# A change to a kernel

A Trainium2 kernel in raw Bass. Each change is traced through the code before it is run; then its result is given, and at the end why.

## The inputs

From the reference program:

~~~python
D_MODEL = 2048
BATCH = 1
SEQ = 128
DEPTH = 1
DEC_BATCH = 1
DEC_SEQ = 512
PAST_LEN = 128
GRID_W = 64
HEAD_DIM = 128
N_DIFF_HEADS = 8
DIFF_QK_DIM = HEAD_DIM // 2
N_GQA_HEADS = 8
N_GQA_KV_HEADS = 2
GQA_GROUP = N_GQA_HEADS // N_GQA_KV_HEADS
MIX_WIDTH = (N_DIFF_HEADS + N_GQA_HEADS) * HEAD_DIM
DIFF_QK_W = N_DIFF_HEADS * 2 * DIFF_QK_DIM
DIFF_V_W = N_DIFF_HEADS * HEAD_DIM
GQA_Q_W = N_GQA_HEADS * HEAD_DIM
GQA_KV_W = N_GQA_KV_HEADS * HEAD_DIM
IN_PROJ_W = 2 * DIFF_QK_W + DIFF_V_W + GQA_Q_W + 2 * GQA_KV_W
N_EXPERTS = 16
CAPACITY_FACTOR = 2
D_EXPERT = D_MODEL // 2
Q_BLOCK = 128
ROPE_THETA = 10000.0
NORM_EPS = 1e-6
N_MOD = 6
kernel_name = "hybrid_diff_gqa_ec_diffusion_step"
~~~

The reference program's inputs, by name, type and shape:

~~~text
x_prompt: float32 [1, 128, 2048]
x_sample: float32 [1, 512, 2048]
c: float32 [1, 2048]
cache_diff_k: float32 [1, 1, 128, 8, 2, 64]
cache_diff_v: float32 [1, 1, 128, 8, 128]
cache_gqa_k: float32 [1, 1, 128, 2, 128]
cache_gqa_v: float32 [1, 1, 128, 2, 128]
c_ctx: float32 [2048]
norm1_g: float32 [1, 2048]
norm2_g: float32 [1, 2048]
w_mod: float32 [1, 2048, 12288]
b_mod: float32 [1, 12288]
w_in: float32 [1, 2048, 4608]
w_out: float32 [1, 2048, 2048]
diff_lambda_q1: float32 [1, 64]
diff_lambda_k1: float32 [1, 64]
diff_lambda_q2: float32 [1, 64]
diff_lambda_k2: float32 [1, 64]
diff_subln_g: float32 [1, 128]
gqa_q_norm_g: float32 [1, 128]
gqa_k_norm_g: float32 [1, 128]
w_router: float32 [1, 2048, 16]
w_expert_gate: float32 [1, 16, 2048, 1024]
w_expert_up: float32 [1, 16, 2048, 1024]
w_expert_down: float32 [1, 16, 1024, 2048]
final_norm_g: float32 [2048]
~~~

## The kernel

This version passes the check below. Parts that the changes do not touch are left out, as marked.

~~~python
import math
from contextlib import ExitStack
import numpy as np
import concourse.bass as bass
from concourse import mybir
from concourse.alu_op_type import AluOpType as ALU
F32 = mybir.dt.float32
F32R = mybir.dt.float32r
BF16 = mybir.dt.bfloat16
U32 = mybir.dt.uint32
ACT = mybir.ActivationFunctionType
AX = mybir.AxisListType.X
P = 128
D = 2048
KC = D // P
LAT, CTX = 512, 128
TOK = LAT + CTX
NT = TOK // P
TL = LAT // P
PAST = 128
NB = 512
HD = 128
DH, GH, KVH = 8, 8, 2
HEADS = DH + GH
# ... lines 25 to 27 left out
NE = 16
DE = 1024
CL, CX = 2 * LAT // NE, 2 * CTX // NE
CAP = CL + CX
# ... lines 32 to 34 left out
DQ = HD // 2
SLOT = 2048
HALF = 1024
RING_A, RING_B, RING_M, RING_O = 4, 2, 2, 4
PLACES = 8
HI_B = 3
HI_D = 3
# ... lines 42 to 44 left out
ROW_PAD = 16
# ... lines 46 to 84 left out
    at, after = {}, []
# ... lines 86 to 186 left out
def build(nc, a, rope, outs):
# ... lines 188 to 191 left out
    with ctx:
        def sb(name, shape, dt=F32):
            return ctx.enter_context(nc.sbuf_tensor(name, shape, dt))
        def sem(name):
            return ctx.enter_context(nc.semaphore(name))
        acc_d = nc.dram_tensor("acc_d", [TOK, D], F32, kind="Internal").ap()
        x1_d = nc.dram_tensor("x1_d", [TOK, D], F32, kind="Internal").ap()
        rstd_d = nc.dram_tensor("rstd_d", [TOK, ROW_PAD], F32, kind="Internal").ap()
# ... lines 200 to 202 left out
        H0 = 0
        L0 = H0 + KC * TOK
        Q0 = L0 + KC * TOK
        K0 = Q0 + HEADS * TOK
        R0 = K0 + (DH + KVH) * (TOK + PAST)
        W0 = R0 + RING_B * SLOT
# ... lines 209 to 221 left out
        OUT_AT = [R0, R0 + SLOT, K0 + HI_D * HALF, K0 + HI_D * HALF + SLOT]
        E_LAST = W0 + 7040
        E_AT = [E_LAST, R0, L0, R0 + SLOT, L0 + SLOT, K0 + HI_D * HALF, L0 + 2 * SLOT, K0 + HI_D * HALF + SLOT,
                L0 + 3 * SLOT, L0 + 4 * SLOT, K0, Q0 + 4 * SLOT]
        assert len(E_AT) == RING_E and E_LAST + SLOT == END and K0 + SLOT <= OUT_AT[2] and OUT_AT[3] + SLOT <= R0
        parts_B = rounded_views("B", [("x_hi", H0, KC, TOK), ("x_lo", L0, KC, TOK), ("w_lo", R0, RING_B, SLOT),
                                      ("w_hi", W0, HI_B, HALF)])
        parts_D = rounded_views("D", [("oT_hi", H0, HEADS, TOK), ("oT_lo", L0, HEADS, TOK), ("w_hi", K0, HI_D, HALF),
                                      ("w_lo2", OUT_AT[2], 1, SLOT), ("w_lo3", OUT_AT[3], 1, SLOT),
                                      ("w_lo0", OUT_AT[0], 1, SLOT), ("w_lo1", OUT_AT[1], 1, SLOT)])
        arena = sb("arena", [P, END])
        def at(off, *dims):
            v = arena[:, off:off + int(np.prod(dims))]
            if len(dims) == 2:
                v = v.rearrange("p (a b) -> p a b", a=dims[0])
            elif len(dims) == 3:
                v = v.rearrange("p (a b c) -> p a b c", a=dims[0], b=dims[1])
            elif len(dims) == 4:
                v = v.rearrange("p (a b c d) -> p a b c d", a=dims[0], b=dims[1], c=dims[2])
            return v
        xrows = at(Q0, NT, D)
        xT = at(L0, KC, TOK)
        junkA = at(W0, D)
        vrows = at(H0 + RING_A * SLOT, P)[0:32, :]
        brows = at(H0 + RING_A * SLOT + 128, P)[0:96, :]
        lamv = at(K0 + (DH + KVH - 1) * (TOK + PAST), 2, 2, DQ)
        prows = at(H0 + RING_A * SLOT + 256, 2 * P)[0:24, :]
        cdk_rows = at(H0 + RING_A * SLOT + 512, DH * HD)
        cgk_rows = at(H0 + RING_A * SLOT + 1536, KVH * HD)
        grows = at(H0 + RING_A * SLOT + 1792, P)[0:33, :]
        macs = at(Q0, 2, D)
        assert 2 * D <= DH * TOK
        qT = at(Q0, HEADS, TOK)
        kT = at(K0, DH + KVH, TOK + PAST)
        V = at(H0, NT + 1, VW)
        assert (NT + 1) * VW == 12 * TOK
        ropeK = at(M0 + RING_M * SLOT, TL, 2, HD)
# ... lines 259 to 265 left out
        E = at(W0, 2, 2, TOK)
        PT = at(W0 + 2560, 2, TOK)
        orows = [at(W0 + 3840, HEADS, HD), at(H0 + 12 * TOK, HEADS, HD),
                 at(W0 + 6912, HEADS, HD)]
        assert 12 * TOK + HEADS * HD <= KC * TOK and W0 + 6912 + HEADS * HD <= END
        osq = at(W0 + 5888, DH * HD)
        oT = at(L0, HEADS, TOK)
        x1 = at(Q0, NT, D)
        G1 = at(W0, 2, D)
        gtmp = at(W0 + 4096, NB)
        LATE_BUF = [E_LAST, E_LAST + NB, K0 + HI_D * HALF + 2 * SLOT]
        assert LATE_BUF[2] + NB <= R0
        late_acc = at(E_LAST + 2 * NB, 2, NB)
        g2rows = at(LATE_BUF[2], P)[0:2 * KC]
        junkD = at(W0 + 4608, NB // 2).bitcast(BF16)
        wr = at(W0 + 4864, KC, NE)
        wrm = at(W0 + 5120, 2, KC, NE)
        logit = at(W0 + 5632, NT, NE)
        aff = at(W0 + 5712, NT, NE)
        x1T = at(W0 + 5792, 2, 4 * P)
        assert W0 + 5792 + 8 * P <= E_LAST
        oT_hi, oT_lo = [parts_D["oT_hi"][i] for i in HI_AT], parts_D["oT_lo"]
        xs = at(H0, D + ROW_PAD)
        xsP = at(W0 + 4096, D)
# ... lines 290 to 299 stand in the diff
        G2 = at(W0 + 2048, D)
        fgB = at(W0, D)
        junkF = at(R0, D)
        finals = [x1[:, t, :] for t in range(TL)] + [at(E_AT[0], D)]
        ident = sb("ident", [P, P])
        vecT = sb("vecT", [P, 65])
        sublnT = sb("sublnT", [P, 1])
        bmodT = sb("bmodT", [P, 96])
# ... lines 308 to 331 left out
        rstdP = sb("rstdP", [P, NT, ROW_PAD])
        cst2 = sb("cst2", [2, 2 * NE])
        ones = at(W0 + 6816, P)[0:2]
        cstB = sb("cstB", [P, 2, NE])
        lmax = sb("lmax", [P, NT])
        affT = at(W0, TOK)[0:NE, :]
        vals = at(W0 + TOK, CAP)[0:NE, :]
        idx = at(W0 + TOK + CAP, CAP)[0:NE, :].bitcast(U32)
        idxf = at(W0 + TOK + 2 * CAP, CAP)[0:NE, :]
        g2T = sb("g2T", [P, 2, KC])
        gateC = sb("gateC", [CAP, NE])
        idxC = sb("idxC", [CAP, NE + 1], U32)
        gcol = sb("gcol", [CAP, 1])
        ssf = sb("ssf", [P, NT])
        ssr, rrow = ms2[0:CAP, 0:2], ms2[0:CAP, 2:3]
        rf = sb("rf", [P, NT])
        ps = ctx.enter_context(nc.psum_tensor("ps", [P, 8 * 512], F32))
        def bank(i, n=1):
            return ps[:, 512 * i:512 * (i + n)]
        c_in = sem("c_in")
        mod_landed = [sem(f"mod_landed{i}") for i in range(PLACES + RING_M)]
        w_landed = [sem(f"w_landed{i}") for i in range(RING_B)]
        out_landed = [sem(f"out_landed{i}") for i in range(RING_O)]
        mod_used = sem("mod_used")
        mod_done = sem("mod_done")
        mac_done = [sem(f"mac_done{v}") for v in range(2)]
        pick_ready = sem("pick_ready")
# ... lines 359 to 367 stand in the diff
        w_hi_ready = sem("w_hi_ready")
        w_lo_ready = sem("w_lo_ready")
        x_hi_ready = sem("x_hi_ready")
        x_lo_ready = sem("x_lo_ready")
        out_used = sem("out_used")
        xlanded = [sem(f"xlanded{i}") for i in range(RING_E)]
# ... lines 374 to 428 left out
        x1_squared = sem("x1_squared")
        rt_done = sem("rt_done")
# ... lines 431 to 449 left out
        gathered = sem("gathered")
        xs_scaled = sem("xs_scaled")
        t1_done = sem("t1_done")
# ... lines 453 to 481 left out
        def by_pairs(v):
            return v.rearrange("q (i p r) -> q i r p", p=P, r=2)
# ... lines 484 to 536 left out
        def unit(u):
# ... lines 538 to 540 left out
            scale = (DQ if j < DH else HD) ** -0.5
# ... lines 542 to 575 left out
        def _(sp):
# ... lines 577 to 604 left out
            def chunk_e(e, j):
                s = slot_e(j)
                if j < 16:
                    src = (wg_v, wu_v)[j % 2][bass.ds(e, 1), j // 2].rearrange("e p m -> (e p) m")
                    sp.dma_start(at(s, D), src).then_inc(xlanded[j % RING_E], 16)
                else:
                    src = wd_v[bass.ds(e, 1), j - 16].rearrange("e p n -> (e p) n")
                    sp.dma_start(at(s, D), src).then_inc(xlanded[j % RING_E], 16)
# ... lines 613 to 620 left out
            for cols, src in ((slice(DH * HD, VW), gv_d), (slice(0, NB), dv_d)):
                sp.dma_start(V[:, 0:TL, cols], src[0:LAT, :].rearrange("(t p) c -> p t c", p=P)).then_inc(v_in, 16)
                sp.dma_start(V[:, NT, cols], src[LAT:TOK, :]).then_inc(v_in, 16)
# ... lines 624 to 631 left out
            for t in range(NT):
                sp.dma_start(x1[:, t, :], x_dram(t)).then_inc(x_in[t], 16)
# ... lines 634 to 645 left out
            sp.wait_ge(rt_done, 4 * NT)
            sp.wait_ge(x1_squared, 4 * NT)
# ... lines 648 to 672 left out
        def _(pe):
# ... lines 674 to 678 left out
            for step in STEPS:
# ... lines 680 to 705 left out
                elif kind == "cols":
                    pe.wait_ge(mod_copied, step[1] + 1)
                    b = xp_bank(transposes_before(step))
                    for g in range(4):
                        cols = mstage[:, P * g:P * (g + 1)] if step[1] < 4 else by_pairs(mstage)[:, g // 2, g % 2, :]
# ... lines 711 to 778 left out
            def four_scored(u):
                _, _, comps, _, _, _ = unit(u)
                qs, ks = slice(P * TL, P * NT), slice(LAT + PAST, LAT + PAST + CTX)
                for i, j in enumerate(four_heads(u)):
                    for c in range(comps):
                        rows = slice(0, HD) if comps == 1 else slice(DQ * c, DQ * (c + 1))
# ... lines 785 to 787 left out
            def scores(u):
# ... lines 789 to 801 left out
                for n, (c, lo, hi) in enumerate(parts):
                    if n == 3:
                        pe.wait_ge(tail_scored, TAILS[u])
                    rows = slice(0, HD) if comps == 1 else slice(DQ * c, DQ * (c + 1))
# ... lines 806 to 877 left out
            def raw_transposes(n, t):
# ... lines 879 to 882 left out
                rows = by_pairs(x1[:, t, NB * n:NB * (n + 1)])
                for c in range(4):
                    mm = pe.transpose(bank(5 + i % 2)[:, P * c:P * (c + 1)], rows[:, c // 2, c % 2, :], ident[:, :])
                mm.then_inc(rt_done, 1)
# ... lines 887 to 896 left out
            for i in range(32):
# ... lines 898 to 921 left out
                if i in LATE_SUM_AT:
                    q = LATE_SUM_AT[i]
                    for v in range(2):
                        pe.wait_ge(late_done[v], KC * (q + 1))
                    for v in range(2):
                        for c in range(4):
                            col = 256 + KC * v + 4 * q + c
                            mm = pe.matmul(bank(7)[:, col:col + 1], late_acc[:, v, P * c:P * (c + 1)], pick[:, 0, 0:1],
# ... lines 930 to 936 stand in the diff
                    pe.wait_ge(wr_in, 16)
                    for k in range(KC):
                        mm = pe.matmul(bank(5)[0:2, 0:NE], modT[:, 3, :, k], wr[:, k, :], start=(k == 0), stop=(k == KC - 1))
                    mm.then_inc(cst_done, 1)
                if i == 6:
                    pe.wait_ge(cst_taken, 1)
                    pe.matmul(bank(6)[:, 0:2 * NE], ones[:, :], cst2[:, :], start=True, stop=True).then_inc(cst_done, 1)
                if n > 0 and 1 <= h <= NT:
                    if n == 1 and h == 1:
                        pe.wait_ge(router_w, 2)
                        pe.wait_ge(cst_taken, 2)
                    raw_transposes(n - 1, h - 1)
# ... lines 949 to 955 stand in the diff
                router(*turn.pop(0))
            while turn:
                router(*turn.pop(0))
            pe.wait_ge(out_taken, 4 * NT)
            pe.wait_ge(route_ready, 2)
# ... lines 961 to 964 left out
            pe.transpose(bank(3)[0:CAP, 0:NE], vals[:, :], ident[0:NE, 0:NE])
            pe.transpose(bank(3)[0:CAP, NE:2 * NE], idxf[:, :], ident[0:NE, 0:NE])
            pe.transpose(bank(3)[0:CX, 2 * NE:3 * NE], idxf[:, CL:CAP], ident[0:NE, 0:NE]).then_inc(route_turned, 1)
            pe.wait_ge(cols_ready, 1)
            def gathered_transposes(first):
                for k in range(KC):
                    if first and k % 6 == 0:
                        pe.wait_ge(xs_scaled, k // 6 + 1)
                    mm = pe.transpose(bank((3, 7, 4)[k // 6])[:, CAP * (k % 6):CAP * (k % 6 + 1)],
                                      xsP[0:CAP, P * k:P * (k + 1)], ident[0:CAP, 0:CAP])
                    if first and k in (5, 11):
                        mm.then_inc(t1_done, 1)
                mm.then_inc(t1_done, 1)
            def landed(e, j):
                pe.wait_ge(xlanded[j % RING_E], e * (16 * (XCH // RING_E)) + 16 * (j // RING_E + 1))
            def latent_round(b, rows, w_pair, start, stop):
                for q in range(4):
                    mm = pe.matmul(bank(b)[32 * q:32 * q + 32, :], rows[:, 32 * (q % 2):32 * (q % 2) + 32], w_pair[q // 2],
                                   start=start, stop=stop, skip_group_check=True)
                return mm
            def context_round(b, rows, w_four, start, stop):
                for q in range(4):
                    mm = pe.matmul(bank(b)[32 * q:32 * q + 32, :], rows, w_four[q], start=start, stop=stop,
# ... lines 988 to 1012 left out
            with pe.Fori(0, NE) as e:
                for i in range(6):
# ... lines 1015 to 1019 left out
                    if i == 3:
                        pe.wait_ge(xs_scaled, e + 4)
# ... lines 1022 to 1061 left out
        def _(act):
            was_taken(act, 0)
            act.activation(ctmp[:, :], vecT[:, 0:32], ACT.Exp, scale=-1.0).then_inc(silu_exp, 1)
# ... lines 1065 to 1067 left out
            def block_out(b):
# ... lines 1069 to 1072 left out
                for t in range(NT):
                    act.wait_ge(proj_done, NT * o + t + 1)
                    if b == 5:
                        act.activation(V[:, t if t < TL else NT, NB:2 * NB], bank(t), ACT.Copy).then_inc(proj_taken, 1)
                        continue
                    if former:
                        act.wait_ge(xp_done, transposes_before(("rows", former[-1], t)) + 1)
# ... lines 1080 to 1083 left out
                    act.activation(prow[:, t, :], bank(t), ACT.Copy).then_inc(proj_taken, 1)
# ... lines 1085 to 1090 left out
            for step in STEPS:
# ... lines 1092 to 1107 left out
                elif kind == "modcopy":
                    mi = step[1]
                    act.wait_ge(mod_done, mi + 1)
                    if mi > 0 and GROUPS[mi - 1] != 2:
                        act.wait_ge(xp_done, transposes_before(("cols", mi - 1)) + 1)
                    elif mi > 0:
                        act.wait_ge(mod_stored, 64)
                    act.activation(mstage, bank(5), ACT.Copy).then_inc(mod_copied, 1)
                elif kind == "split":
# ... lines 1117 to 1121 left out
                    act.activation(w_hi, raw, ACT.Copy).then_inc(w_hi_ready, 1)
                elif kind == "xsplit":
# ... lines 1124 to 1126 left out
                    for dst in (parts_B["x_hi"][k], xT[:, k, :]):
                        for v, cols in ((0, slice(0, LAT)), (1, slice(LAT, TOK))):
                            ins = act.activation(dst[:, cols], xT[:, k, cols], ACT.Identity, bias=modT[:, 0, v, k:k + 1],
                                                 scale=A1[:, v, k:k + 1])
# ... lines 1131 to 1133 left out
                elif kind == "rows":
# ... lines 1135 to 1137 left out
                    if blk in (0, 1):
                        dst = qT[:, 4 * blk:4 * blk + 4, P * t:P * (t + 1)]
                    elif blk in (6, 7):
                        dst = qT[:, DH + 4 * (blk - 6):DH + 4 * (blk - 5), P * t:P * (t + 1)]
                    else:
                        col = P * t if t < TL else LAT + PAST
                        dst = kT[:, 4 * (blk - 2):4 * (blk - 1), col:col + P] if blk < 4 else kT[:, DH:DH + KVH, col:col + P]
# ... lines 1145 to 1147 left out
                elif kind == "cache":
# ... lines 1149 to 1151 left out
                    act.activation(kT[:, h0:h0 + n, LAT:LAT + PAST], b[:, 0:n * HD].rearrange("p (h t) -> p h t", h=n),
                                   ACT.Copy).then_inc(xp_taken[i % 2], 1)
            def exps(u):
                t, j, comps, keys, _, scale = unit(u)
# ... lines 1156 to 1158 left out
                if is_four(u):
                    act.activation(four_probs(u), four_probs(u), ACT.Exp, scale=scale).then_inc(exp_done, 1)
# ... lines 1161 to 1166 left out
            def take_ot(i, b):
# ... lines 1168 to 1170 left out
                dst = oT[:, 4 * at_:4 * at_ + 4, P * t:P * (t + 1)]
                src = b.rearrange("p (h t) -> p h t", h=4)
                if r < 2:
                    act.activation(dst, src, ACT.Copy, scale=sublnT[:, 0:1]).then_inc(ot_taken, 1)
                else:
                    act.activation(dst, src, ACT.Copy).then_inc(ot_taken, 1)
            def take_diff(u):
# ... lines 1178 to 1185 left out
                else:
                    act.activation(orow_of(t)[:, j, :], O_ps, ACT.Copy, scale=rsum[:, u % 4, 0:1]).then_inc(diff_taken, 1)
            def high_out(i):
# ... lines 1189 to 1193 left out
                act.activation(w_hi, raw, ACT.Copy).then_inc(wo_hi, 1)
            def high_head(e):
                act.activation(oT_hi[e][:, :], oT[:, e, :], ACT.Copy).then_inc(o_hi, 1)
            exps(0)
            for u in range(UNITS):
# ... lines 1199 to 1208 left out
                ins = act.activation(PT[:, u % 2, 0:min(keys, LAT)], four_ps[:, 0:min(keys, LAT)], ACT.Copy)
                if keys > LAT:
                    ins = act.activation(PT[:, u % 2, LAT:keys], fifth_ps[:, 0:keys - LAT], ACT.Copy)
# ... lines 1212 to 1236 left out
            def squares(n, tiles):
                for t in tiles:
                    i = NT * n + t
                    act.wait_ge(x1_done, i + 1)
                    if i > 0:
                        act.wait_ge(x1_squared, i)
                    act.activation(junkD, x1[:, t, NB * n:NB * (n + 1)], ACT.Square,
                                   accum_out=ss2[:, t, n:n + 1]).then_inc(x1_squared, 1)
            def take_raw(i):
                act.wait_ge(rt_done, i + 1)
                if i >= 2:
                    act.wait_ge(logits_done, i - 1)
                act.activation(x1T[:, i % 2, :], bank(5 + i % 2), ACT.Copy).then_inc(rt_taken, 1)
            def store_rows(n):
                cols = slice(NB * n, NB * (n + 1))
                for dst in (x1_d, acc_d):
                    act.dma_start(dst[:, cols].rearrange("(t p) n -> p t n", p=P), x1[:, :, cols]).then_inc(early_stored, 16)
# ... lines 1254 to 1266 left out
            act.activation(aff[:, :, :], logit[:, :, :], ACT.Exp).then_inc(lexp_done, 1)
            act.wait_ge(r_spread, 1)
            for t in range(NT):
                act.dma_start(rstd_d[P * t:P * (t + 1), :], rstdP[:, t, :]).then_inc(r_stored, 16)
            act.wait_ge(g2_stored, 16)
# ... lines 1272 to 1280 stand in the diff
            act.dma_start(fgB, final_g.partition_broadcast(P)).then_inc(fg_in, 16)
            act.sem_inc(y_taken, 1)
            def final_squares(t):
                act.wait_ge(x_in[t], 48)
                if t > 0:
                    act.wait_ge(f_squared, t)
                act.activation(junkF, finals[t], ACT.Square, accum_out=ssf[:, t:t + 1]).then_inc(f_squared, 1)
            for e in range(NE):
                if e + 1 < NE:
                    scale_gathered(e + 1, slice(0, D))
                else:
                    act.sem_inc(xs_scaled, 1)
                act.wait_ge(lat_done, e + 1)
                act.activation(sgL, bank(0), ACT.Silu).then_inc(sig_done, 1)
                act.wait_ge(ht_done, 2 * e + 1)
                act.activation(hTL.rearrange("p b h c -> p (b h c)"), bank(3), ACT.Copy).then_inc(hT_ready, 1)
                act.wait_ge(xused, e * XCH + 16)
                act.activation(sgC[0:2 * CXP, :], bank(2)[2 * CXP:4 * CXP, :], ACT.Silu).then_inc(sig_done, 1)
                act.wait_ge(ht_done, 2 * e + 2)
                act.activation(hTC.rearrange("p b h c -> p (b h c)"), bank(7)[:, 0:8 * CXP], ACT.Copy).then_inc(hT_ready, 1)
# ... lines 1301 to 1306 left out
                for n in range(2):
                    act.activation(xrow_out[CL:CAP, NB * n:NB * (n + 1)], bank(6)[CXP * n:CXP * n + CX, :], ACT.Copy)
                act.wait_ge(xused, e * XCH + 24)
                act.activation(xrow_out[0:CL, 0:2 * NB], bank(4, 2)[0:CL, :], ACT.Copy).then_inc(half_taken, 1)
                act.activation(xrow_out[0:CL, 2 * NB:4 * NB], bank(4, 2)[CL:2 * CL, :], ACT.Copy).then_inc(y_taken, 1)
            for t in range(3, NT):
                final_squares(t)
            for h in range(2):
                act.wait_ge(rows_ready, NE + h)
                act.wait_ge(f_squared, NT + h)
                act.activation(junkF[0:CAP, 0:2 * NB], xrow_out[0:CAP, 2 * NB * h:2 * NB * (h + 1)], ACT.Square,
                               accum_out=ssr[:, h:h + 1]).then_inc(f_squared, 1)
        @block.gpsimd
        def _(pool):
# ... lines 1321 to 1332 left out
            pool.dma_start(prows[8:24, :], b_mod[0:1, 3 * D:5 * D].rearrange("o (i m) -> (o i) m", m=2 * P))\
# ... lines 1334 to 1343 left out
            def mod_chunk(n):
# ... lines 1345 to 1347 left out
                pool.dma_start(at(where, D), w_mod_v[k, :, m * D:(m + 1) * D]).then_inc(mod_landed[s], 16)
# ... lines 1349 to 1357 left out
            for v in range(2):
                pool.dma_start(mod_d[0, v:v + 1, :], b_mod[0:1, 2 * D:3 * D]).then_inc(bias_in, 16)
            dk_v = new_dk.rearrange("b o t h c d -> (b o t) (h c d)")
            for step in STEPS:
# ... lines 1362 to 1364 left out
                elif kind == "modcopy" and GROUPS[step[1]] == 2:
                    pool.wait_ge(bias_in, 32)
                    pool.wait_ge(mod_copied, step[1] + 1)
                    for r in range(4):
                        pool.dma_start(mod_d[0, :, NB * r:NB * (r + 1)],
                                       mstage[32 * r:32 * r + 2, :], accum_op=ALU.add).then_inc(mod_stored, 16)
# ... lines 1371 to 1375 left out
                elif kind == "shape" and step[1] in KEY_BLOCKS and step[2] == TL:
                    b = step[1]
                    if b == 8:
                        pool.wait_ge(roped, ROPED.index((8, TL)) + 1)
                        dst, src = new_gk.rearrange("b o t h d -> (b o t) (h d)"), prow[:, TL, 0:KVH * HD]
                    else:
                        pool.wait_ge(proj_taken, proj_count(b, TL))
                        dst, src = dk_v[:, (b - 2) * NB:(b - 1) * NB], prow[:, TL, :]
                    pool.dma_start(dst, src).then_inc(k_out, 16)
# ... lines 1385 to 1395 left out
            def late_load(j):
# ... lines 1397 to 1400 left out
                pool.dma_start(at(LATE_BUF[j % 3], NB), w_mod_v[k, :, 5 * D + NB * q:5 * D + NB * (q + 1)])\
                    .then_inc(late_landed[j % 3], 16)
            pool.wait_ge(scored, UNITS)
            late = 0
            for n in range(3):
                upto = 3 + sum(c for i, c in LATE_AT.items() if i < 8 * (n + 1))
# ... lines 1407 to 1413 stand in the diff
                pool.wait_ge(x1_done, NT * 3 + t + 1)
                for dst, stored in ((x1_d, raw_stored), (acc_d, acc_stored)):
                    pool.dma_start(dst[P * t:P * (t + 1), cols], x1[:, t, cols]).then_inc(stored, 16)
            pool.wait_ge(ms2_ready, 1)
            power(rstd2[:, :], ms2[:, :], NT, rstd2_ready)
            pool.wait_ge(cols_ready, 1)
# ... lines 1420 to 1422 left out
            pool.wait_ge(r_stored, 16 * NT)
            def gather(e):
                for cols, rows in ((slice(0, D), x1_d), (slice(D, D + ROW_PAD), rstd_d)):
                    pool.indirect_dma_start(xs[0:CAP, cols], None, rows[:, :],
                                            bass.IndirectOffsetOnAxis(ap=idxC[:, e:e + 1], axis=0)).then_inc(gathered, 16)
# ... lines 1428 to 1437 stand in the diff
                pool.indirect_dma_start(acc_d[:, :], bass.IndirectOffsetOnAxis(ap=idxC[:, e:e + 1], axis=0),
                                        xrow_out[0:CAP, :], None, compute_op=ALU.add).then_inc(scattered, 16)
                pool.wait_ge(scattered, 16 * (e + 1))
                pool.sem_inc(row_free, 1)
            pool.wait_ge(xs_scaled, NE + 2)
            pool.indirect_dma_start(xs[0:CAP, 0:D], None, acc_d[:, :],
                                    bass.IndirectOffsetOnAxis(ap=idxC[:, NE - 1:NE], axis=0)).then_inc(gathered, 16)
# ... lines 1445 to 1448 left out
            pool.tensor_tensor(rrow, ssr[:, 0:1], mhalf[0:CAP, 0:1], ALU.pow).then_inc(frstd_ready, 1)
            pool.wait_ge(rows_ready, NE + 2)
            pool.wait_ge(y_out, 16 * NT)
            pool.indirect_dma_start(y_sample[0], bass.IndirectOffsetOnAxis(ap=idxC[0:CL, NE - 1:NE], axis=0),
                                    xrow_out[0:CL, :], None).then_inc(scattered, 16)
            pool.indirect_dma_start(y_prompt[0], bass.IndirectOffsetOnAxis(ap=idxC[0:CX, NE:NE + 1], axis=0),
                                    xrow_out[CL:CAP, :], None).then_inc(scattered, 16)
            pool.wait_ge(scattered, 16 * (NE + 1))
        @block.vector
        def _(dve):
# ... lines 1459 to 1463 left out
            def bc(v, n, axis=1):
                shape = list(v.shape)
                shape.insert(axis, n)
                return v.unsqueeze(axis).broadcast_to(shape)
# ... lines 1468 to 1472 left out
            def mean_squares(b):
                W, h = (KVH * HD, KVH) if b == 8 else (NB, NB // HD)
                for t in range(NT):
# ... lines 1476 to 1480 left out
                    ins = dve.tensor_reduce(ssg[:, t, 0:h], rz[:, 0:W].rearrange("p (h d) -> p h d", h=h), AX, ALU.add)
                    link(ins)
                dve.tensor_scalar(ssg[:, :, 0:h], ssg[:, :, 0:h], 1.0 / HD, EPS, ALU.mult, ALU.add).then_inc(rowms_ready, 1)
            def shape_rows(b, t):
# ... lines 1485 to 1490 left out
                if b >= 6:
# ... lines 1492 to 1495 left out
                    link(dve.tensor_tensor(v3, v3, bc(rg[:, t, 0:h], HD, 2), ALU.mult))
                    if t == TL:
                        dve.tensor_tensor(v3, v3, bc(gains[:, 1 if b == 8 else 0, :], h), ALU.mult).then_inc(roped, 1)
# ... lines 1499 to 1506 left out
                dve.tensor_tensor(y3, vv, bc(tab[:, 0, :], grp), ALU.mult)
                for hf in range(2):
# ... lines 1509 to 1511 left out
                    ins = dve.tensor_tensor(half(rz[:, 0:W], hf), half(v, 1 - hf), bc(s, grp), ALU.mult)
                link(ins)
                dve.tensor_tensor(v, ry[:, 0:W], rz[:, 0:W], ALU.add).then_inc(roped, 1)
# ... lines 1515 to 1544 left out
            for step in STEPS:
# ... lines 1546 to 1562 left out
                elif kind == "xn":
                    t = step[1]
                    dve.wait_ge(x_squared, t + 1)
                    dve.tensor_scalar(ssx[:, t:t + 1], ssx[:, t:t + 1], 1.0 / D, EPS, ALU.mult, ALU.add).then_inc(ms_ready, 1)
# ... lines 1567 to 1580 left out
                elif kind == "bmod":
                    i = transposes_before(step)
                    b = take(i)
                    dve.tensor_copy(bmodT[:, :], b[:, 0:96]).then_inc(xp_taken[i % 2], 1)
# ... lines 1585 to 1593 left out
                elif kind == "lam":
                    link(dve.tensor_tensor(lamv[:, 0], lamv[:, 0], lamv[:, 1], ALU.mult))
                    dve.tensor_reduce(lams[:, :], lamv[:, 0], AX, ALU.add).then_inc(lam_sum, 1)
# ... lines 1597 to 1643 left out
            def maxima(u):
                t, j, comps, keys, _, scale = unit(u)
# ... lines 1646 to 1654 left out
                dve.tensor_scalar(nmax[:, u % 4, 0:comps], mx[:, 0:comps], -scale, None, ALU.mult).then_inc(max_done, 1)
# ... lines 1656 to 1659 left out
            def four_combine(u):
                probs = four_probs(u)
                _, total, inverse, factor = four_stats(u)
# ... lines 1663 to 1672 left out
                dve.tensor_tensor(probs[:, 0:4, :], probs[:, 0:4, :], probs[:, 4:8, :], ALU.add).then_inc(probs_ready, 1)
            def combine(u):
# ... lines 1675 to 1687 left out
                dve.scalar_tensor_tensor(out=E[:, u % 2, 0, 0:keys], in0=E[:, u % 2, 1, 0:keys], scalar=coef[:, 0:1],
                                         in1=E[:, u % 2, 0, 0:keys], op0=ALU.mult, op1=ALU.add).then_inc(probs_ready, 1)
# ... lines 1690 to 1699 left out
            def head_squares(t, r):
# ... lines 1701 to 1705 left out
                link(dve.tensor_reduce(sso[:, v, hs], o3, AX, ALU.add))
                dve.tensor_scalar(sso[:, v, hs], sso[:, v, hs], 1.0 / HD, EPS, ALU.mult, ALU.add).then_inc(oms_ready, 1)
            def head_norms(t, r):
# ... lines 1709 to 1711 left out
                dve.tensor_tensor(od, od, bc(ro[:, t // TL, hs], HD, 2), ALU.mult).then_inc(onorm_ready, 1)
# ... lines 1713 to 1746 left out
            def residual(n):
                for t in range(NT):
# ... lines 1749 to 1753 left out
                    cols = slice(NB * n, NB * (n + 1))
                    if i > 0:
                        dve.wait_ge(x1_done, i)
                    dve.tensor_tensor(gtmp, bank(t), G1[:, v, cols], ALU.mult).then_inc(out_taken, 1)
                    dve.wait_ge(out_taken, i + 1)
                    dve.tensor_tensor(x1[:, t, cols], x1[:, t, cols], gtmp, ALU.add).then_inc(x1_done, 1)
# ... lines 1760 to 1762 left out
            for v in range(2):
                dve.tensor_tensor(wrm[:, v], wr[:, :, :], bc(A2[:, v, :], NE, 2), ALU.mult).then_inc(router_w, 1)
            def late_piece(j):
# ... lines 1766 to 1770 left out
                for v in range(2):
                    if k == 0:
                        ins = dve.tensor_scalar(late_acc[:, v, :], piece, cT[:, k, v:v + 1], None, ALU.mult)
                    else:
                        dve.wait_ge(late_done[v], j)
                        ins = dve.scalar_tensor_tensor(out=late_acc[:, v, :], in0=piece, scalar=cT[:, k, v:v + 1],
                                                       in1=late_acc[:, v, :], op0=ALU.mult, op1=ALU.add)
                    ins.then_inc(late_done[v], 1)
            late = 0
            dve.wait_ge(g1_in, 16)
            for i in range(32):
# ... lines 1782 to 1788 stand in the diff
                    low_out(i + HI_D)
                if i == 30:
# ... lines 1791 to 1797 stand in the diff
                    for v in range(2):
                        ins = dve.tensor_scalar(cst2[:, NE * v:NE * (v + 1)], bank(5)[0:2, 0:NE], ident[0:2, v:v + 1], None,
                                                ALU.mult)
                    ins.then_inc(cst_taken, 1)
                if i == 6:
                    dve.wait_ge(cst_done, 2)
# ... lines 1804 to 1807 left out
            dve.wait_ge(x1_squared, 4 * NT)
            link(dve.tensor_reduce(ms2[:, :], ss2[:, :, :], AX, ALU.add))
            dve.tensor_scalar(ms2[:, :], ms2[:, :], 1.0 / D, EPS, ALU.mult, ALU.add).then_inc(ms2_ready, 1)
            dve.wait_ge(rstd2_ready, 1)
            dve.tensor_copy(rstdP[:, :, :], bc(rstd2[:, :], ROW_PAD, 2)).then_inc(r_spread, 1)
            dve.wait_ge(logits_done, 4 * NT)
            for t in range(NT):
                ins = dve.scalar_tensor_tensor(out=logit[:, t, :], in0=bank(7)[:, NE * t:NE * (t + 1)],
                                               scalar=rstd2[:, t:t + 1], in1=cstB[:, 0 if t < TL else 1, :],
                                               op0=ALU.mult, op1=ALU.add)
            link(ins)
            link(dve.tensor_reduce(lmax[:, :], logit[:, :, :], AX, ALU.max))
            dve.tensor_tensor(logit[:, :, :], logit[:, :, :], bc(lmax[:, :], NE, 2), ALU.subtract).then_inc(route_ready, 1)
            dve.wait_ge(lexp_done, 1)
            link(dve.tensor_reduce(lmax[:, :], aff[:, :, :], AX, ALU.add))
            link(dve.reciprocal(lmax[:, :], lmax[:, :]))
            dve.tensor_tensor(aff[:, :, :], aff[:, :, :], bc(lmax[:, :], NE, 2), ALU.mult).then_inc(route_ready, 1)
# ... lines 1825 to 1836 left out
            dve.tensor_scalar(idxf[:, CL:CAP], idxf[:, CL:CAP], float(LAT), None, ALU.add).then_inc(route_ready, 1)
            dve.wait_ge(route_turned, 2)
            link(dve.tensor_copy(gateC[:, :], bank(3)[0:CAP, 0:NE]))
            link(dve.tensor_copy(idxC[:, 0:NE], bank(3)[0:CAP, NE:2 * NE]))
            dve.tensor_scalar(idxC[0:CX, NE:NE + 1], bank(3)[0:CX, 3 * NE - 1:3 * NE], -float(LAT), None, ALU.add)\
                .then_inc(cols_ready, 1)
            dve.wait_ge(out_done, 4 * NT)
            lat, con = slice(0, CL), slice(CL, CAP)
            kinds = ((0, lat), (1, con))
            groups = [(g, min(6, KC - 6 * g)) for g in range(3)]
            def scaled(g):
                n = groups[g][1]
                src = bank((3, 7, 4)[g])[:, 0:n * CAP].rearrange("p (k c) -> p k c", k=n)
                for v, cs in kinds:
                    ins = dve.tensor_tensor(xstage[:, 6 * g:6 * g + n, cs], src[:, :, cs],
                                            bc(A2[:, v, 6 * g:6 * g + n], cs.stop - cs.start, 2), ALU.mult)
                return ins
            def shifted(ks):
                dve.tensor_tensor(xL[:, ks, :], xstage[:, ks, lat], bc(modT[:, 3, 0, ks], CL, 2), ALU.add)
                return dve.tensor_tensor(xC[:, ks, 0:CX], xstage[:, ks, con], bc(modT[:, 3, 1, ks], CX, 2), ALU.add)
            def expert_rows(e):
                dve.wait_ge(t1_done, e + 4)
# ... lines 1859 to 1863 left out
                dve.tensor_tensor(hidL, bank(1), sgL, ALU.mult).then_inc(hid_ready, 1)
                dve.wait_ge(sig_done, e * 2 + 2)
                dve.tensor_tensor(hidC[0:2 * CXP, :], bank(2)[0:2 * CXP, :], sgC[0:2 * CXP, :], ALU.mult).then_inc(hid_ready, 1)
# ... lines 1867 to 1869 left out
                dve.tensor_copy(gcol[:, :], gateC[:, bass.ds(e, 1)]).then_inc(gcol_ready, 1)
            def expert_turn(e):
# ... lines 1872 to 1874 left out
                for n in range(2, 4):
                    ins = dve.tensor_copy(xrow_out[CL:CAP, NB * n:NB * (n + 1)], bank(6)[CXP * n:CXP * n + CX, :])
# ... lines 1877 to 1879 left out
                for h, taken, at_least in ((0, half_taken, e + 1), (1, y_taken, e + 2)):
                    cs = slice(2 * NB * h, 2 * NB * (h + 1))
                    dve.wait_ge(taken, at_least)
                    ins = dve.scalar_tensor_tensor(out=xrow_out[0:CAP, cs], in0=xrow_out[0:CAP, cs], scalar=gcol[:, 0:1],
                                                   in1=G2[0:CAP, cs], op0=ALU.mult, op1=ALU.mult)
# ... lines 1885 to 1888 left out
            for g in range(3):
                dve.wait_ge(t1_done, g + 1)
# ... lines 1891 to 1900 left out
            def final_mean(t):
                dve.wait_ge(f_squared, t + 1)
                dve.tensor_scalar(ssf[:, t:t + 1], ssf[:, t:t + 1], 1.0 / D, EPS, ALU.mult, ALU.add).then_inc(fms_ready, 1)
# ... lines 1904 to 1910 left out
                final_mean(t)
                final_scale(t)
            dve.wait_ge(row_free, NE)
            dve.wait_ge(con_out, NE)
            for n in range(2, 4):
                ins = dve.tensor_copy(xrow_out[CL:CAP, NB * n:NB * (n + 1)], bank(6)[CXP * n:CXP * n + CX, :])
# ... lines 1917 to 1923 stand in the diff
                link(dve.scalar_tensor_tensor(out=xrow_out[0:CAP, cs], in0=xrow_out[0:CAP, cs], scalar=gcol[:, 0:1],
                                              in1=G2[0:CAP, cs], op0=ALU.mult, op1=ALU.mult))
                dve.tensor_tensor(xrow_out[0:CAP, cs], xrow_out[0:CAP, cs], xs[0:CAP, cs], ALU.add).then_inc(rows_ready, 1)
            for t in range(3, NT):
                final_mean(t)
            final_scale(3)
            dve.wait_ge(f_squared, NT + 2)
            link(dve.tensor_tensor(ssr[:, 0:1], ssr[:, 0:1], ssr[:, 1:2], ALU.add))
            dve.tensor_scalar(ssr[:, 0:1], ssr[:, 0:1], 1.0 / D, EPS, ALU.mult, ALU.add).then_inc(fms_ready, 1)
            final_scale(4)
            dve.wait_ge(frstd_ready, NT + 1)
            for h in range(2):
                cs = slice(2 * NB * h, 2 * NB * (h + 1))
                ins = dve.scalar_tensor_tensor(out=xrow_out[0:CAP, cs], in0=xrow_out[0:CAP, cs], scalar=rrow,
                                               in1=fgB[0:CAP, cs], op0=ALU.mult, op1=ALU.mult)
            ins.then_inc(rows_ready, 1)
def rope_tables():
    t = np.arange(LAT)
    row, col = (t // GRID_W).astype(np.float32), (t % GRID_W).astype(np.float32)
    cols = []
    for dim in (DQ, HD):
        sec = dim // 2
        inv = (10000.0 ** (-np.arange(0, sec, 2, dtype=np.float32) / sec)).astype(np.float32)
        ang = np.stack([row[:, None] * inv, col[:, None] * inv], axis=1)
        sign = np.array([-1.0, 1.0], np.float32)[None, None, :, None]
        both = np.stack([ang, ang], axis=2)
        cols += [np.cos(both).reshape(LAT, dim), (np.sin(both) * sign).reshape(LAT, dim)]
    return np.concatenate(cols, axis=1).astype(np.float32)
# ... lines 1952 to 1955 left out
_OUTS = [(1, CTX, D), (1, LAT, D), (1, 1, CTX, DH, 2, DQ), (1, 1, CTX, DH, HD), (1, 1, CTX, KVH, HD),
# ... lines 1957 to 1972 left out
~~~

## The check

Each version is built for the chip and then run in the instruction-level simulator with its race detector on. The run must end, and the outputs must be finite and agree with the reference within bounds. A version can fail by a data race, a semaphore race, a deadlock, NaN or inf, wrong values, a read of memory that it has not written, or a refusal by the build. The simulator fills memory that was never written with NaN and refuses most reads of bytes that still belong to an earlier tile.

## Change 1, to the kernel above

~~~diff
--- before.py
+++ after.py
@@ -290,10 +290,13 @@
         xstage = at(H0 + 2064, KC, CAP)
         xL = at(H0 + 3344, KC, CL)
         xC = at(H0 + 4368, KC, CXP)
-        sgL = at(H0 + 4880, NB)
-        sgC = at(H0 + 5392, NB)
-        hidL = at(H0 + 5904, NB)
-        hidC = at(H0 + 6416, NB)
+        sgL = at(K0 + SLOT, NB)
+        sgC = at(K0 + SLOT + NB, NB)
+        hidL = at(OUT_AT[3] + SLOT, NB)
+        hidC = at(W0 + 6144, NB)
+        assert K0 + SLOT + 2 * NB <= OUT_AT[2] and OUT_AT[3] + SLOT + NB <= R0 and W0 + 6144 + NB <= E_LAST
+        AHEAD = range(1, 6)
+        ahead = [x1[:, t, :] for t in range(TL)] + [at(H0 + 4880, D)]
         hTL = at(H0 + 6928, 4, 2, CL)
         hTC = at(H0 + 7440, 4, 2, CXP)
         xrow_out = at(H0 + 8192, D)
@@ -359,9 +362,9 @@
         late_landed = [sem(f"late_landed{i}") for i in range(3)]
         late_done = [sem(f"late_done{v}") for v in range(2)]
         late_summed = sem("late_summed")
-        g2T_ready = sem("g2T_ready")
+        g2_ready = sem("g2_ready")
         g2_turned = sem("g2_turned")
-        g2rows_ready = sem("g2rows_ready")
+        rows_ahead = sem("rows_ahead")
         g2_stored = sem("g2_stored")
         mod_copied = sem("mod_copied")
         cT_zero = sem("cT_zero")
@@ -930,7 +933,7 @@
                                            start=(q == 0 and v == 0 and c == 0), stop=(q == 3), skip_group_check=True)
                     mm.then_inc(late_summed, 1)
                 if i == 30:
-                    pe.wait_ge(g2T_ready, 1)
+                    pe.wait_ge(g2_ready, 1)
                     pe.wait_ge(rt_taken, 3 * NT)
                     pe.transpose(bank(6)[0:2 * KC, 0:P], g2T.rearrange("p v k -> p (v k)"), ident[:, :]).then_inc(g2_turned, 1)
                 if i == 3:
@@ -949,7 +952,7 @@
                     turn.append((n - 1, h - 1))
                     if len(turn) > 1:
                         router(*turn.pop(0))
-            pe.wait_ge(g2rows_ready, 1)
+            pe.wait_ge(g2_ready, 2)
             for t in range(NT):
                 raw_transposes(3, t)
                 turn.append((3, t))
@@ -1272,9 +1275,14 @@
             act.dma_start(G2[0:CL, :], mod_d[1, 0].partition_broadcast(CL)).then_inc(g2_in, 16)
             act.dma_start(G2[CL:CAP, :], mod_d[1, 1].partition_broadcast(CX)).then_inc(g2_in, 16)
             def scale_gathered(n, cols):
-                act.wait_ge(gathered, 32 * (n + 1))
-                act.activation(xsP[0:CAP, cols].rearrange("c (i r p) -> c i r p", r=2, p=P), by_pairs(xs[0:CAP, cols]), ACT.Copy,
-                               scale=xs[0:CAP, D:D + 1]).then_inc(xs_scaled, 1)
+                if n in AHEAD:
+                    act.wait_ge(rows_ahead, 32 * len(AHEAD))
+                    rows, factor = ahead[n - 1], rstdP[0:CAP, n - 1, 0:1]
+                else:
+                    act.wait_ge(gathered, 32 * (n + 1 - (len(AHEAD) if n > 0 else 0)))
+                    rows, factor = xs, xs[0:CAP, D:D + 1]
+                act.activation(xsP[0:CAP, cols].rearrange("c (i r p) -> c i r p", r=2, p=P), by_pairs(rows[0:CAP, cols]), ACT.Copy,
+                               scale=factor).then_inc(xs_scaled, 1)
             for g in range(3):
                 scale_gathered(0, slice(6 * P * g, min(6 * P * (g + 1), D)))
             act.wait_ge(cols_ready, 1)
@@ -1407,7 +1415,7 @@
                 while late < min(upto, 4 * KC):
                     late_load(late)
                     late += 1
-            pool.wait_ge(g2rows_ready, 1)
+            pool.wait_ge(g2_ready, 2)
             pool.dma_start(mod_d[1].rearrange("v (k p) -> (v k) p", p=P), g2rows).then_inc(g2_stored, 16)
             for t in range(NT):
                 cols = slice(NB * 3, D)
@@ -1428,10 +1436,16 @@
             pool.sem_inc(row_free, 1)
             gather(0)
             pool.wait_ge(acc_stored, N_STORED)
+            pool.wait_ge(rt_done, 4 * NT)
+            pool.wait_ge(x1_squared, 4 * NT)
+            for e in AHEAD:
+                for dst, rows in ((ahead[e - 1], x1_d), (rstdP[:, e - 1, :], rstd_d)):
+                    pool.indirect_dma_start(dst[0:CAP, :], None, rows[:, :],
+                                            bass.IndirectOffsetOnAxis(ap=idxC[:, e:e + 1], axis=0)).then_inc(rows_ahead, 16)
             pool.wait_ge(t1_done, 3)
-            gather(1)
+            gather(len(AHEAD) + 1)
             for e in range(NE - 1):
-                if e + 2 < NE:
+                if len(AHEAD) + 1 < e + 2 < NE:
                     pool.wait_ge(t1_done, e + 4)
                     gather(e + 2)
                 pool.wait_ge(rows_ready, e + 1)
@@ -1782,7 +1796,7 @@
                 n, h = i // 8, i % 8
                 if i == 31:
                     dve.wait_ge(g2_turned, 1)
-                    dve.tensor_copy(g2rows, bank(6)[0:2 * KC, 0:P]).then_inc(g2rows_ready, 1)
+                    dve.tensor_copy(g2rows, bank(6)[0:2 * KC, 0:P]).then_inc(g2_ready, 1)
                 if h == 7:
                     residual(n)
                 if i + HI_D < 32:
@@ -1791,7 +1805,7 @@
                     dve.wait_ge(late_summed, 4)
                     dve.wait_ge(logits_done, 3 * NT - 1)
                     dve.tensor_tensor(g2T[:, :, :], bank(7)[:, 256:256 + 2 * KC].rearrange("p (v k) -> p v k", v=2),
-                                      bc(bmodT[:, 5 * KC:6 * KC], 2), ALU.add).then_inc(g2T_ready, 1)
+                                      bc(bmodT[:, 5 * KC:6 * KC], 2), ALU.add).then_inc(g2_ready, 1)
                 if i == 3:
                     dve.wait_ge(cst_done, 1)
                     dve.memset(ones[:, :], 1.0)
@@ -1917,7 +1931,7 @@
             ins.then_inc(con_taken, 1)
             dve.wait_ge(gcol_ready, NE)
             dve.wait_ge(con_taken, NE + 1)
-            dve.wait_ge(gathered, 32 * NE + 16)
+            dve.wait_ge(gathered, 32 * (NE - len(AHEAD)) + 16)
             for h, taken, at_least in ((0, half_taken, NE), (1, y_taken, NE + 1)):
                 cs = slice(2 * NB * h, 2 * NB * (h + 1))
                 dve.wait_ge(taken, at_least)
~~~

### Trace

Step 1. The hunks, in order.
- Buffers: `sgL`, `sgC`, `hidL` and `hidC` leave H0+4880..6928 for K0+2048, K0+2560, OUT_AT[3]+2048 and W0+6144. `AHEAD` = 1..5, and `ahead` is the four tiles `x1[:, 0..3, :]` plus H0+4880.
- Semaphores: `g2T_ready` and `g2rows_ready` merge into `g2_ready`; `rows_ahead` is new.
- PE: waits of `g2_ready` 1 at i == 30 and 2 after the loop.
- ACT `scale_gathered`: experts 1..5 wait on `rows_ahead` 160 and read `ahead` with `rstdP`; the others wait on a rebased `gathered`.
- Pool: `g2_ready` 2 before the g2 store; ten indirect DMAs before `t1_done` 3; then `gather(6)`; loop gathers only for e+2 > 6.
- DVE: the increments are renamed, and the final `gathered` wait is rebased.

Step 2. Space. H0=0, L0=10240, Q0=20480, K0=30720, R0=30720+10*768=38400, W0=42496. OUT_AT[2]=33792, OUT_AT[3]=35840.
- `sgL` is 32768..33280 and `sgC` 33280..33792. E_AT[10] is 30720..32768 and E_AT[5] starts at 33792, so no expert slot is touched.
- `hidL` is 37888..38400: E_AT[7] ends at 37888 and R0 starts at 38400.
- `hidC` is W0+6144..6656: `xsP` ends at W0+6144 and E_LAST is W0+7040.
The new asserts hold. All stay fp32 SBUF operands.

Step 3. Do the moved buffers meet earlier users? `hidL` lies on `g2rows`, which the Pool store to `mod_d[1]` reads. ACT has `act.wait_ge(g2_stored, 16)` ahead of its expert loop, and DVE writes `hidL` only after ACT's `sig_done`. `hidC` lies on `x1T`, read by router matmuls. DVE's `dve.wait_ge(logits_done, 4 * NT)` precedes it. `sgL` and `sgC` lie on the third `w_hi` piece of the output projection; ACT's write follows `lat_done`, which PE raises after those matmuls. Closed.

Step 4. Are the `ahead` tiles free? x1 is last read by stores, squares and raw transposes. Pool waits on `acc_stored` N_STORED, `rt_done` 20 and `x1_squared` 20, and passed `x1_done` 20 for its own stores. The early stores' wait and the `raw_stored` wait are in left-out lines, but `gather(0)` already needs x1_d complete. Tile 4 of x1 is E_AT[11] (28672), which explains H0+4880 for the fifth tile: 4880..6928, between `xC` (4368+512=4880) and `hTL` (6928). The PE matmuls that read the old `oT_hi` there are ahead of `rt_done` 20. These hold on the printed lines.

Step 5. `rstdP[0:80, e-1, :]` is overwritten by gathers. Its readers are the five stores to `rstd_d`, and `pool.wait_ge(r_stored, 16 * NT)` stands before. Five slots for five experts: indices 0..4. The Trainium skill's GPSIMD page places indirect DMAs on that queue, and the operand form is the one `gather` already uses.

Step 6. `g2_ready`. DVE raises it to 1 at i == 30. At i == 31 DVE first waits on `g2_turned`, which PE raises after its wait of 1. Value 2 therefore means the g2rows copy. No other increment exists, so no ambiguity and no cycle.

Step 7. `gathered` counts. `gather(0)` gives 32. `gather(6)` gives 64; ACT n=6 waits on 32*(7-5)=64. Loop e=5 gives gather 7 after `t1_done` 9, total 96, and ACT n=7 waits on 96. The last, e=13, gives gather 15: total 11*32=352; n=15 waits on 32*11=352. The final gather makes 368, and DVE waits on 32*11+16=368. `rows_ahead`: ten DMAs give 160, the one awaited value, so completion of all ten is required. Counts agree.

Step 8. `xs` reuse. `gather(6)` follows `t1_done` 3, so expert 0's three scalings are over. `gather(7)` follows `t1_done` 9, meaning expert 6's transposes are over, hence its scaling too. Closed.

Step 9. `xsP` reuse. The old ACT wait for n=1 was `gathered` 64. That value needed `gather(1)`, issued only after `pool.wait_ge(t1_done, 3)`. It therefore also told ACT that PE had finished reading `xsP` for expert 0. What carries this order now? For n=1 ACT runs `act.wait_ge(rows_ahead, 32 * len(AHEAD))`. The ten DMAs that raise it are issued before Pool's `t1_done` 3 wait; their waits are `acc_stored`, `rt_done` and `x1_squared`, none downstream of the expert-0 transposes.

Step 10. ACT's own instructions between `scale_gathered(0, ...)` and `scale_gathered(1, slice(0, D))`: `act.wait_ge(cols_ready, 1)`, the `fgB` DMA, `act.sem_inc(y_taken, 1)`. `cols_ready` is raised by DVE before PE begins `gathered_transposes`; it orders nothing after them. By hand: ACT raises `xs_scaled` to 1, 2, 3. PE, on value 3, starts `pe.transpose(..., xsP[0:CAP, P * k:P * (k + 1)], ...)` for k = 12..15, and may still be on k = 0..11. ACT, with `rows_ahead` at 160, rewrites all of `xsP[0:CAP, 0:D]`. Nothing orders that write after PE's reads. The big-picture page of the Trainium skill says engines run in parallel and synchronise only through semaphores. The finding stands: a write-after-read race on W0+4096..6144.

Step 11. Is n=2 exposed too? PE transposes expert e+1 inside trip e, at the `xs_scaled` e+4 wait. ACT in trip 0 waits on `lat_done` 1, `ht_done` 2 and `xused` 24 before trip 1's write. The exact places of those increments are left out, but the last of them come late in trip 0, after the transposes. n=2..5 look ordered; from n=6 the old chain through `gathered` holds again from n=7, while n=6 relies on trip 4's waits. Only n=1 has no PE-side wait at all.

Step 12. Weighing. Spaces, counts and the semaphore merge hold, with no cycle. The unordered pair is certain in the dependence graph, although ten gathers may delay the ACT write past the reads in time. A race detector should name it; wrong values would be the less likely form. The forecast is a data race on `xsP` between ACT's scaling of expert 1 and PE's expert-0 transposes.

Verdict before the run: it fails with a data race (chance of passing: 10 in 100).

### Result

The version failed with a data race.

~~~text
RaceCondition: Single-core race (core 0)
WRITE(arena) without proper synchronization with prior op READ(arena) which is PE instruction #4764, but this WRITE is only synchronized with PE instructions through #4763.
Prior Instruction I-6274 :  PE Matmult wait:S[xs_scaled]>=1 out=[dt.float32@ps_set+1536:[[4096, 128], [1, 80]]] in=[dt.float32@ident_set:[[128, 80], [1, 80]], dt.float32@arena_set+46592:[[51584, 80], [1, 128]]] start_tensor_calc=True stop_tensor_calc=True is_transpose=True tile_size=(128, 128) tile_position=(0, 0) 
Current Instruction I-8147 : ACT Activation wait:S[rows_ahead]>=160 out=[dt.float32@arena_set+46592:[[51584, 80], [1, 2048]]] in=[dt.float32@arena_set+20480:[[51584, 80], [256, 8], [1, 2], [2, 128]], 0, dt.float32@rstdP_set:[[80, 80], [1, 1]], 0] func=ActivationFunctionType.Copy  update:S[xs_scaled]++1
~~~

## Why change 1 failed

Another version passed the same check. Against the failing version:

~~~diff
--- before.py
+++ after.py
@@ -1275,6 +1275,8 @@
             act.dma_start(G2[0:CL, :], mod_d[1, 0].partition_broadcast(CL)).then_inc(g2_in, 16)
             act.dma_start(G2[CL:CAP, :], mod_d[1, 1].partition_broadcast(CX)).then_inc(g2_in, 16)
             def scale_gathered(n, cols):
+                if n > 0:
+                    act.wait_ge(t1_done, n + 2)
                 if n in AHEAD:
                     act.wait_ge(rows_ahead, 32 * len(AHEAD))
                     rows, factor = ahead[n - 1], rstdP[0:CAP, n - 1, 0:1]
~~~

The message names ACT's write of `xsP` (arena+46592, W0+4096) for expert 1 against PE's first expert-0 transpose, which reads the same address. ACT raises `xs_scaled` three times for expert 0, then calls `scale_gathered(1, slice(0, D))`. In the changed code its data wait is `act.wait_ge(rows_ahead, 32 * len(AHEAD))`, 160. Pool issues those ten DMAs before `pool.wait_ge(t1_done, 3)`, so the value 160 says nothing about expert 0's transposes. PE #4764, the k = 0 transpose, is already outside what ACT knows ("only through #4763").

In the passing kernel, ACT waited for `gathered` 64. That needed `gather(1)`, issued after `t1_done` 3, so the order came through Pool.

The repair adds `act.wait_ge(t1_done, n + 2)`. For n = 1 this is 3, the increment on the last expert-0 transpose; for n = 2 it is 4, expert 1's. This cures the race, because it is a completion wait on the reader.

The deciding rule, that engines run in parallel and are ordered only through semaphores, is on the skill's architecture page. By it a chip has the same hazard: if ACT gets ahead, PE transposes expert 1's rows as expert 0's. How often the timing would expose it is not run.

The trace in hindsight. The forecast was right, and by the real cause. Steps 9 and 10 decided it: the lost chain from `gathered` 64 through Pool to `t1_done` 3, and no PE-side wait between ACT's two calls. The message's address, 46592, equals W0+4096 with W0 = 42496. Steps 4 and 11 rested partly on left-out lines, as they said. The repaired version's pass supports steps 2 to 8 in the simulator. It does not settle step 11's view that n = 2 to 6 were ordered without the new wait, since the repair adds that wait for every n above 0.

To carry over. When a change swaps the semaphore that a producer waits on, list what the old value implied through other engines, above all that a reader had finished with the single buffer about to be overwritten. Then find the line that still implies it, starting with the first trip.
